# A change to a kernel

A Trainium2 kernel in Tile for eight cores. Each change is traced through the code before it is run; then its result is given, and at the end why.

## The inputs

From the reference program:

~~~python
D_MODEL = 1024
BATCH = 1
SEQ = 512
DEPTH = 1
GRID_W = 64
CTX_LEN = 256
F_GROUP_W = 128
F_WIDTH = D_MODEL // 2
F_GROUPS = F_WIDTH // F_GROUP_W
D_INNER = (3 * D_MODEL) // 2
SSD_HEAD_DIM = 64
SSD_HEADS = D_INNER // SSD_HEAD_DIM
SSD_GROUPS = 4
D_STATE = 128
CONV_W = 3
CHUNK = 128
CONV_CH = D_INNER + 2 * SSD_GROUPS * D_STATE
N_BRANCH = 2
P_IN = F_WIDTH + D_INNER + CONV_CH + 2 * SSD_HEADS + N_BRANCH * D_MODEL
N_EXPERTS = 16
EC_FACTOR = 2
EXPERT_FF = D_MODEL
N_MOD = 6
RMS_EPS = 1e-6
kernel_name = "hybrid_fnet_ssd_ec_moe_dit_block"
_drawn_inputs = setup_float32
def setup_float32(seed: int = 0) -> dict:
    key = jax.random.key(0)
    ks = jax.random.split(key, 32)
    nrm = lambda k, shape, s: jax.random.normal(k, shape, jnp.float32) * s
    L = DEPTH
    dt0 = jnp.exp(jax.random.uniform(ks[12], (L, 2, SSD_HEADS), jnp.float32, np.log(1e-3), np.log(1e-1)))
    return {
        'x': nrm(ks[0], (BATCH, SEQ, D_MODEL), 1.0),
        'c': nrm(ks[1], (BATCH, D_MODEL), 1.0),
        'ctx': nrm(ks[2], (BATCH, CTX_LEN, D_MODEL), 1.0),
        'c_ctx': nrm(ks[3], (D_MODEL,), 1.0),
        'w_mod': nrm(ks[4], (L, D_MODEL, N_MOD * D_MODEL), 0.5 * D_MODEL ** -0.5),
        'b_mod': nrm(ks[5], (L, N_MOD * D_MODEL), 0.02),
        'norm_mix_pre': 1.0 + nrm(ks[6], (L, D_MODEL), 0.05),
        'norm_mix_post': 1.0 + nrm(ks[7], (L, D_MODEL), 0.05),
        'norm_ffn_pre': 1.0 + nrm(ks[8], (L, D_MODEL), 0.05),
        'norm_ffn_post': 1.0 + nrm(ks[9], (L, D_MODEL), 0.05),
        'w_in': nrm(ks[10], (L, D_MODEL, P_IN), D_MODEL ** -0.5),
        'conv_w': nrm(ks[11], (L, CONV_W, CONV_CH), CONV_W ** -0.5),
        'conv_b': nrm(ks[13], (L, CONV_CH), 0.02),
        'dt_bias': dt0 + jnp.log(-jnp.expm1(-dt0)),
        'a_log': jnp.log(jax.random.uniform(ks[14], (L, 2, SSD_HEADS), jnp.float32, 1.0, 16.0)),
        'd_skip': 1.0 + nrm(ks[15], (L, SSD_HEADS), 0.1),
        'ssd_norm': 1.0 + nrm(ks[16], (L, D_INNER), 0.05),
        'w_fourier': nrm(ks[17], (L, F_WIDTH, D_MODEL), F_WIDTH ** -0.5),
        'w_ssd_out': nrm(ks[18], (L, D_INNER, D_MODEL), D_INNER ** -0.5),
        'b_gate': nrm(ks[19], (L, N_BRANCH, D_MODEL), 0.1),
        'w_out': nrm(ks[20], (L, D_MODEL, D_MODEL), D_MODEL ** -0.5),
        'w_router': nrm(ks[21], (L, D_MODEL, N_EXPERTS), D_MODEL ** -0.5),
        'w_e_gate': nrm(ks[22], (L, N_EXPERTS, D_MODEL, EXPERT_FF), D_MODEL ** -0.5),
        'w_e_up': nrm(ks[23], (L, N_EXPERTS, D_MODEL, EXPERT_FF), D_MODEL ** -0.5),
        'w_e_down': nrm(ks[24], (L, N_EXPERTS, EXPERT_FF, D_MODEL), EXPERT_FF ** -0.5),
    }
def setup_float32(seed=0):
    import zlib
    import numpy as np
    out = dict(_drawn_inputs(seed))
    spreads = {}
    factors = {'c_ctx': 2.756, 'norm_ffn_post': 3.822}
    for name, (base, spread) in spreads.items():
        noise = np.random.default_rng([zlib.crc32(name.encode()), seed]).standard_normal(out[name].shape)
        drawn = base * np.exp(spread * noise) if base else spread * noise
        out[name] = __import__('jax').numpy.asarray(drawn.astype(out[name].dtype))
    for name, factor in factors.items():
        out[name] = (out[name] * factor).astype(out[name].dtype)
    return out
def setup_inputs():
    return {k: jnp.asarray(v).astype(jnp.bfloat16) for k, v in setup_float32(0).items()}
~~~

## The kernel

This version passes the check below.

~~~python
import ml_dtypes
import numpy as np
import concourse.bass as bass
from concourse import mybir
F32 = mybir.dt.float32
F16 = mybir.dt.float16
BF = mybir.dt.bfloat16
ALU = mybir.AluOpType
ACTF = mybir.ActivationFunctionType
AX = mybir.AxisListType
ALL8 = (("core_a", "core_b", "hbm"))
GROUPS = [list(range(8))]
EPS = 1e-6
def input_shard_spec():
    return {
        "w_e_gate": (None, ALL8, None, None),
        "w_e_up": (None, ALL8, None, None),
        "w_e_down": (None, ALL8, None, None),
    }
def _consts():
    bf = ml_dtypes.bfloat16
    k = np.arange(128)[:, None]
    s = np.arange(128)[None, :]
    ident = (k == s)
    idb = np.concatenate([ident, np.full((128, 128), 1.0 / 1536)], axis=1).astype(bf)
    tri = np.concatenate([k <= s, k >= s, k > s, k < s, np.ones((128, 128)), ident], axis=1).astype(np.float16)
    pe0 = (k == (s % 64))
    pe1 = (k == (64 + s % 64))
    blk = ((k // 64) == (s // 64))
    jq = ((k % 64) == (np.arange(64)[None, :]))
    io = np.tile(np.arange(64)[None, :], (128, 2))
    s2 = ((k % 32) == np.arange(32)[None, :])
    ch = np.concatenate([pe0, pe1, blk, jq, io, s2], axis=1).astype(np.float16)
    n = np.arange(512)
    cs = (np.cos(2 * np.pi * ((n[:, None] * n[None, :]) % 512) / 512) / 16).astype(np.float16)
    ns = (-np.sin(2 * np.pi * ((n[:, None] * n[None, :]) % 512) / 512) / 16).astype(np.float16)
    seq = np.stack([cs.reshape(4, 128, 512), ns.reshape(4, 128, 512)]).transpose(2, 0, 1, 3).reshape(128, 4096)
    m = np.arange(128)
    cc = np.cos(2 * np.pi * ((m[:, None] * m[None, :]) % 128) / 128) / 16
    sc = np.sin(2 * np.pi * ((m[:, None] * m[None, :]) % 128) / 128) / 16
    fch = np.zeros((8, 128, 128), np.float16)
    for r in range(8):
        h = slice(64 * (r % 2), 64 * (r % 2) + 64)
        fch[r, :, :64] = cc[:, h]
        fch[r, :, 64:] = sc[:, h]
    sel = np.zeros((8, 80, 128), bf)
    own = np.zeros((8, 128, 8), np.float32)
    for r in range(8):
        for a in (0, 32, 64):
            sel[r, a + 2 * r, 0:64] = 1
            sel[r, a + 2 * r + 1, 64:128] = 1
        own[r, :, r] = 1
    f32c = np.concatenate([np.eye(128), (k % 64 == s % 64) / 1024.0, (np.arange(128) % 64)[:, None]], axis=1).astype(np.float32)
    return idb, tri, ch, seq, fch, sel, own, f32c
def kernel(tc, ins, outs):
    E_ = mybir.EngineType
    with tc.manual_schedule(engines={E_.PE, E_.Activation, E_.DVE, E_.SP}):
        _kernel(tc, ins, outs)
def _kernel(tc, ins, outs):
    nc = tc.nc
    out = outs[0]
    idb_n, tri_n, ch_n, seq_n, fch_n, sel_n, own_n, f32_n = _consts()
    idb_d = nc.inline_tensor(idb_n, name="idbc")
    tri_d = nc.inline_tensor(tri_n, name="tric")
    ch_d = nc.inline_tensor(ch_n, name="chc")
    seq_d = nc.inline_tensor(seq_n, name="seqc")
    fch_d = nc.inline_tensor(fch_n, name="fchc")
    sel_d = nc.inline_tensor(sel_n, name="selc")
    own_d = nc.inline_tensor(own_n, name="ownc")
    f32_d = nc.inline_tensor(f32_n, name="f32c")
    sy, ac, ve, gp, pe = nc.sync, nc.scalar, nc.vector, nc.gpsimd, nc.tensor
    with (
        tc.tile_pool(name="big", bufs=1) as bigp,
        tc.tile_pool(name="sb", bufs=1) as sb,
        tc.tile_pool(name="ps", bufs=1, space=bass.MemoryType.PSUM) as psp,
    ):
        slot = dict(
            xin="A", t1a="B", t1b="C", wmod="D", hT="E", win="F", scr="G", scr2="H", cv1="I",
            cv2="A", ws0="B", ws1="C", wo="D", gate0="G", up0="F", gate1="E", HF="H", down0="C",
            up1="A", down1="B", YE="I",
        )
        def big(name, shape, dt=BF):
            return bigp.tile(shape, dt, name=name, tag="big" + slot[name])
        cur = [sb]
        def T(name, shape, dt=F32, tag=None):
            return cur[0].tile(shape, dt, name=name, tag=tag or name)
        def P0(name, shape, dt=F32):
            return sb.tile(shape, dt, name=name, tag=name)
        def Wt(name, shape, dt=F32):
            return cur[0].tile(shape, dt, name=name, tag="w", bufs=7)
        def PS(name, shape, dt=F32, tag="pp", bufs=4):
            return psp.tile(shape, dt, name=name, tag=tag, bufs=bufs)
        def SM(name, shape, dt=F32):
            return psp.tile(shape, dt, name=name, tag="sm", bufs=2)
        def mm(o, l, r, start=True, stop=True, **kw):
            return pe.matmul(o, l, r, start=start, stop=stop, skip_group_check=True, **kw)
        def warm(n, x4=None):
            p = PS("warm", [128, 512], tag="yA", bufs=1)
            for _ in range(n):
                mm(p[:], IDB, x4 if x4 is not None else xo[:])
        def rpow(dst, src, scale=1.0):
            ac.activation(dst, src, ACTF.Ln, bias=epst[:, 0:1], scale=scale)
            ac.activation(dst, dst, ACTF.Exp, scale=-0.5)
        def exch(stream, moves, **kw):
            kind = kw.get("kind", "repeat")
            with tc.collective(replica_groups=GROUPS, shared_outs=[m[0] for m in moves], sems=len(moves), stream=stream) as cc:
                for sem, (d, s_, pat) in zip(cc.sems, moves):
                    cc.remote_dma_broadcast_einops(d, s_, remote_sem=sem, **{kind: pat})
                for sem, (d, s_, pat) in zip(cc.sems, moves):
                    cc.wait_inc(sem, 16, acquire=[d])
        ac.preload_act_table_set("natural_log_exp_and_others")
        epst = T("epst", [128, 1], F32)
        gp.memset(epst[:], EPS)
        xin = big("xin", [128, 6, 1024])
        t1s = [big("t1a", [128, 4, 768], F32), big("t1b", [128, 4, 768], F32)]
        wmod = big("wmod", [128, 6144])
        hT = big("hT", [128, 8, 768], F16)
        win = big("win", [128, 8, 1024])
        scr = big("scr", [128, 8192], F16)
        scr2 = big("scr2", [128, 8192], F16)
        cv1 = big("cv1", [128, 4096], F32)
        seqt = scr2[:, 0:4096].rearrange("p (a b c) -> p a b c", a=2, b=4)
        dU = scr2[:, 4096:7168].rearrange("p (d h c t) -> p d h c t", d=2, h=3, c=4)
        pvA = T("pvA", [128, 128], BF)
        cvr = T("cvr", [5, 512], BF)
        bgr = T("bgr", [2, 128], BF)
        gp.memset(cvr[:], 0.0)
        idb = T("idb", [128, 256], BF)
        trt = T("trt", [128, 768], F16)
        cht = T("cht", [128, 128 * 3 + 64 + 128 + 32], F16)
        f32t = T("f32t", [128, 257], F32)
        cTb = T("cTb", [128, 2, 8], BF)
        wm0 = wmod[:, 0:2048].rearrange("p (k n) -> p k n", k=8)
        wm1 = wmod[:, 2048:6144].rearrange("p (k n) -> p k n", k=8)
        xr = ins["x"][0].rearrange("(t p) d -> p t d", p=128)
        WM = ins["w_mod"][0].rearrange("(k p) n -> p k n", p=128)
        W = ins["w_in"][0].rearrange("(k p) n -> p k n", p=128)
        wdt = T("wdt", [128, 8, 2, 24], BF)
        sy.dma_start(cTb[:, 0, :], ins["c"][0, :].rearrange("(k p) -> p k", p=128), allow_slow_non_contiguous=True)
        sy.dma_start(cTb[:, 1, :], ins["c_ctx"][:].rearrange("(k p) -> p k", p=128), allow_slow_non_contiguous=True)
        sy.dma_start(xin[:, 0:2, :], xr[:, 0:2, :])
        sy.dma_start(idb[:], idb_d[:, :])
        sy.dma_start(xin[:, 2:4, :], xr[:, 2:4, :])
        sy.dma_start(f32t[:, 0:128], f32_d[:, 0:128])
        ps_ = sy.partition_id()
        gs_ = ps_ // 2
        sy.dma_start(wm0, WM[:, :, bass.ds(ps_ * 256, 256)])
        sy.dma_start(xin[:, 4:6, :], ins["ctx"][0].rearrange("(t p) d -> p t d", p=128))
        sy.dma_start(pvA[0:48, :], ins["b_mod"][0, :].rearrange("(a b) -> a b", b=128))
        sy.dma_start(pvA[48:56, :], ins["norm_mix_pre"][0, :].rearrange("(a b) -> a b", b=128))
        for i, nme in enumerate(["norm_mix_post", "norm_ffn_pre", "norm_ffn_post"]):
            sy.dma_start(pvA[56 + 8 * i : 64 + 8 * i, :], ins[nme][0, :].rearrange("(a b) -> a b", b=128))
        sy.dma_start(win[:, :, 512:640], W[:, :, bass.ds(gs_ * 128 + 3584, 128)])
        dbo = T("dbo", [128, 2, 3], BF)
        alo = T("alo", [128, 2, 3], BF)
        dso = T("dso", [128, 3], BF)
        pg_ = gp.partition_id()
        gg_ = pg_ // 2
        cw = ins["conv_w"][0]
        cbv = ins["conv_b"][:, :]
        for lo, n, o in ((0, 192, pg_ * 192), (256, 128, gg_ * 128 + 1536), (384, 128, gg_ * 128 + 2048)):
            gp.dma_start(cvr[0:3, lo : lo + n], cw[:, bass.ds(o, n)])
            gp.dma_start(cvr[3:4, lo : lo + n], cbv[:, bass.ds(o, n)])
        gp.dma_start(cvr[4:5, 0:128], ins["ssd_norm"][:, bass.ds(pg_ * 192 + 64, 128)])
        gp.dma_start(cvr[4:5, 192:256], ins["ssd_norm"][:, bass.ds(pg_ * 192, 64)])
        sy.dma_start(wdt[:].rearrange("p k a b -> p k (a b)"), W[:, :, 4608:4656])
        fch = T("fch", [128, 128], F16)
        selt = T("selt", [80, 128], BF)
        ownt = T("ownt", [128, 8], F32)
        xo = T("xo", [128, 512], BF)
        wr = T("wr", [128, 8, 16], BF)
        G = T("G", [128, 8, 2, 64], F32)
        YF = T("YF", [128, 8, 2, 64], F16)
        SSQ = T("SSQ", [128, 8, 64], F32)
        IDB, O15 = idb[:, 0:128], idb[:, 128:256]
        U, L, SL, SU, ONE, IDH = [trt[:, 128 * i : 128 * i + 128] for i in range(6)]
        PE0, PE1, BLK = [cht[:, 128 * i : 128 * i + 128] for i in range(3)]
        JQ = cht[:, 384:448]
        IOTA = cht[:, 448:576]
        S2 = cht[0:64, 576:608]
        IDF = f32t[:, 0:128]
        HSUM = f32t[:, 128:256]
        SLOT = f32t[:, 256:257]
        early = tc.tile_pool(name="early", bufs=1)
        cur[0] = early.__enter__()
        pid_v = ve.partition_id()
        sil = T("sil", [128, 2, 8], F32)
        ac.activation(sil[:], cTb[:], ACTF.Exp, scale=-1.0)
        ve.tensor_scalar(sil[:], sil[:], 1.0, None, ALU.add)
        ve.reciprocal(sil[:], sil[:])
        ve.tensor_tensor(sil[:], sil[:], cTb[:], ALU.mult)
        cs4 = T("cs4", [128, 8, 4], F16)
        silv = sil[:].rearrange("p c k -> p k c")
        ve.tensor_copy(cs4[:, :, 0:2], silv)
        ve.tensor_tensor(cs4[:, :, 2:4], silv, cs4[:, :, 0:2], ALU.subtract)
        ss = T("ss", [128, 6], F32)
        ss1 = T("ss1", [128, 1], F32)
        rs = T("rs", [128, 6], F32)
        pxs = {}
        rbt = []
        def sq(t):
            if t == 1:
                ve.tensor_tensor_reduce(scr[:, 1024:2048], xin[:, t, :], xin[:, t, :], 1.0, 0.0, ALU.mult, ALU.add, ss1[:])
                ac.copy(ss[:, 1:2], ss1[:])
                return
            ac.activation(scr[:, 0:1024], xin[:, t, :], ACTF.Square, accum_out=ss[:, t : t + 1])
        def tr(t):
            px = PS("hpx", [128, 8, 128], BF)
            for k in range(8):
                pe.transpose(px[:, k, :], xin[:, t, 128 * k : 128 * k + 128], IDB)
            pxs[t] = px
        def scale(t, between=None):
            rb = SM("rb", [128, 128])
            mm(rb[:], rs[:, t : t + 1].to_broadcast([128, 128]), IDF)
            rbs = T("rbs", [128, 6, 128]) if t == 0 else rbt[0]
            rbt.append(rbs)
            if between is not None:
                sq(between)
            ac.copy(rbs[:, t, :], rb[:])
            for a in range(2):
                ve.tensor_tensor(
                    t1s[a][:, :, 128 * t : 128 * t + 128],
                    pxs[t][:, 4 * a : 4 * a + 4, :],
                    rbs[:, t, :].unsqueeze(1).to_broadcast([128, 4, 128]),
                    ALU.mult,
                )
        for t in range(2):
            sq(t)
            tr(t)
        rpow(rs[:, 0:2], ss[:, 0:2], scale=1.0 / 1024)
        scale(0, between=2)
        scale(1, between=3)
        mp = PS("modps", [128, 2, 4], tag="yA", bufs=1)
        for b in range(2):
            for k in range(8):
                mm(mp[:, b, :], wm0[:, k, 128 * b : 128 * b + 128], cs4[:, k, :], start=(k == 0), stop=(k == 7))
        mloc = T("mloc", [128, 2, 2], F32)
        mlo = T("mlo", [128, 2, 2], F32)
        ve.tensor_copy(mlo[:], mp[:, :, 2:4])
        ve.tensor_tensor(mloc[:], mp[:, :, 0:2], mlo[:], ALU.add)
        mall = P0("mall", [128, 8, 4], F32)
        exch("x0", [(mall[:], mloc[:].rearrange("p a b -> p (a b)"), "R p f -> S p R f")])
        ve.tensor_copy(win[0:1, 0, 0:1], mloc[0:1, 0, 0:1])
        sy.dma_start(win[:, :, 0:192], W[:, :, bass.ds(ps_ * 192 + 2048, 192)])
        sy.dma_start(trt[:], tri_d[:, :])
        sy.dma_start(win[:, :, 192:384], W[:, :, bass.ds(ps_ * 192 + 512, 192)])
        sy.dma_start(dbo[:], ins["dt_bias"][0][:, bass.ds(ps_ * 3, 3)].partition_broadcast(128))
        sy.dma_start(alo[:], ins["a_log"][0][:, bass.ds(ps_ * 3, 3)].partition_broadcast(128))
        sy.dma_start(win[:, :, 640:768], W[:, :, bass.ds(gs_ * 128 + 4096, 128)])
        sy.dma_start(win[:, :, 384:512], W[:, :, bass.ds(gs_ * 128, 128)])
        sy.dma_start(dso[:], ins["d_skip"][0][bass.ds(ps_ * 3, 3)].partition_broadcast(128))
        sy.dma_start(wm1, WM[:, :, bass.ds(ps_ * 512 + 2048, 512)])
        sy.dma_start(bgr[:], ins["b_gate"][0].rearrange("a (b c) -> (a b) c", c=128)[bass.ds(ps_ * 2, 2), :])
        sy.dma_start(win[:, :, 768:1024], W[:, :, bass.ds(ps_ * 256 + 4656, 256)])
        sy.dma_start(fch[:], fch_d[bass.ds(ps_, 1), :, :].rearrange("a p f -> (a p) f"))
        sy.dma_start(scr2[:, 0:4096], seq_d[:, :])
        sy.dma_start(cht[:], ch_d[:, :])
        sy.dma_start(f32t[:, 128:257], f32_d[:, 128:257])
        sy.dma_start(selt[:], sel_d[bass.ds(ps_, 1), :, :].rearrange("a p f -> (a p) f"))
        sy.dma_start(ownt[:], own_d[bass.ds(ps_, 1), :, :].rearrange("a p f -> (a p) f"))
        for j in range(2):
            sy.dma_start(xo[64 * j : 64 * j + 64, :], ins["x"][0][bass.ds(ps_ * 64, 64), 512 * j : 512 * j + 512])
        sy.dma_start(wr[:], ins["w_router"][0].rearrange("(k p) n -> p k n", p=128))
        for t in (2, 3):
            tr(t)
        pv = P0("pv", [128, 128], F32)
        p_ = PS("pvps", [128, 80], BF, tag="yB", bufs=1)
        pe.transpose(p_[:], pvA[0:80, :], IDB[0:80, 0:80])
        ve.tensor_copy(pv[:, 0:80], p_[:])
        rpow(rs[:, 2:4], ss[:, 2:4], scale=1.0 / 1024)
        scale(2, between=4)
        scale(3, between=5)
        for t in (4, 5):
            tr(t)
        rpow(rs[:, 4:6], ss[:, 4:6], scale=1.0 / 1024)
        mods = P0("mods", [128, 48, 2], F32)
        ve.tensor_tensor(mods[:, 0:16, :], mall[:].rearrange("p r (b c) -> p (r b) c", c=2), pv[:, 0:16].unsqueeze(2).to_broadcast([128, 16, 2]), ALU.add)
        gx = P0("gx", [128, 8, 2], F32)
        ve.tensor_scalar(gx[:], mods[:, 8:16, :], 1.0, None, ALU.add)
        ve.tensor_tensor(gx[:], gx[:], pv[:, 48:56].unsqueeze(2).to_broadcast([128, 8, 2]), ALU.mult)
        CX, XX = (512, 768), (0, 512)
        cx, xx = slice(512, 768), slice(0, 512)
        wdo = T("wdo", [128, 8, 2, 3], BF)
        ve.tensor_copy(wdo[:], wdt[:, :, :, bass.ds(pid_v * 3, 3)])
        pvb = P0("pvb", [128, 24], F32)
        p2_ = PS("pvps2", [128, 24], BF, tag="yB", bufs=1)
        for i in range(4):
            pe.transpose(p2_[:, 6 * i : 6 * i + 5], cvr[:, 128 * i : 128 * i + 128], IDB[0:5, 0:5])
        warm(6, xin[:, 5, 0:512])
        def affine(k, r, i, onv):
            src = t1s[k // 4][:, k % 4, :]
            if onv:
                ve.tensor_scalar(hT[:, k, r], src[:, r], gx[:, k, i : i + 1], mods[:, k, i : i + 1], ALU.mult, ALU.add)
            else:
                ac.activation(hT[:, k, r], src[:, r], ACTF.Identity, bias=mods[:, k, i : i + 1], scale=gx[:, k, i : i + 1])
        for k in range(8):
            affine(k, xx, 0, k % 3 != 1)
        for i in range(4):
            ve.tensor_copy(pvb[:, 6 * i : 6 * i + 5], p2_[:, 6 * i : 6 * i + 5])
        for t in (4, 5):
            scale(t)
        def proj(blks, rng, tags=None):
            os_ = [PS("prj", [128, 512], tag=t, bufs=4 if t == "pp" else 1) for t in (tags or ["pp"] * len(blks))]
            n = rng[1] - rng[0]
            for k in range(8):
                for o, blk in zip(os_, blks):
                    mm(o[:, 0:n], win[:, k, 128 * blk : 128 * blk + 128], hT[:, k, rng[0] : rng[1]], start=(k == 0), stop=(k == 7))
            return os_
        def conv_a(o, j, np_, n, a_):
            P = slice(0, np_)
            ac.activation(a_, o[P, 0:n], ACTF.Identity, bias=pvb[P, 6 * j + 3 : 6 * j + 4], scale=pvb[P, 6 * j + 1 : 6 * j + 2])
        def conv_v(o, j, np_, nrow, rl, a_):
            P = slice(0, np_)
            w = lambda k: pvb[P, 6 * j + k : 6 * j + k + 1]
            av_ = a_.rearrange("p (r l) -> p r l", r=nrow)
            ov = o[P, 0 : nrow * rl].rearrange("p (r l) -> p r l", r=nrow)
            ve.scalar_tensor_tensor(av_[:, :, 1:rl], ov[:, :, 0 : rl - 1], w(0), av_[:, :, 1:rl], ALU.mult, ALU.add)
            ve.scalar_tensor_tensor(av_[:, :, 0 : rl - 1], ov[:, :, 1:rl], w(2), av_[:, :, 0 : rl - 1], ALU.mult, ALU.add)
        cv2 = big("cv2", [128, 4096], F32)
        aB, a0, a1 = cv1[:, 0:768], cv1[:, 768:1536], cv1[0:64, 1536:2304]
        aC, sz12 = cv1[:, 2304:2816], cv1[:, 2816:3328]
        sz0 = cv1[64:128, 3328:3840]
        z0p = cv2[64:128, 2048:2560]
        gT = cv2[:, 0:1024].rearrange("p (a q) -> p a q", a=2)
        szw12, szw0 = cv2[:, 1024:1536], cv2[64:128, 1536:2048]
        bT = T("bT", [128, 768], F16)
        cTt = T("cTt", [128, 512], F16)
        xs0 = T("xs0", [128, 768], F16)
        xs1 = T("xs1", [64, 768], F16)
        uT = T("uT", [128, 512], F16)
        dtp = T("dt", [128, 6, 6], F32)
        dtr = T("dtr", [128, 6, 6], F32)
        dte = T("dte", [128, 6, 6], F32)
        dt = dtp
        dtA = T("dtA", [128, 6, 6], F32)
        dth = T("dth", [128, 6, 6], F16)
        dtf = T("dtf", [128, 6, 6], F16)
        av = T("av", [128, 6], F32)
        dI = T("dI", [128, 3, 128], F16)
        def dtmm(t0, t1):
            dp = SM("dtps", [128, 4, 6])
            for t in range(t0, t1):
                for k in range(8):
                    mm(dp[:, t - t0, :], hT[:, k, 128 * t : 128 * t + 128], wdo[:, k, :, :].rearrange("p a b -> p (a b)"), start=(k == 0), stop=(k == 7))
            return dp
        def dtraw(dp, t0, t1):
            n = t1 - t0
            ve.tensor_tensor(dtr[:, t0:t1], dp[:, 0:n], dbo[:].rearrange("p a b -> p (a b)").unsqueeze(1).to_broadcast([128, n, 6]), ALU.add)
        def softp(t0, t1):
            ts = slice(t0, t1)
            ac.activation(dte[:, ts], dtr[:, ts], ACTF.Abs)
            ac.activation(dte[:, ts], dte[:, ts], ACTF.Exp, scale=-1.0)
            ac.activation(dte[:, ts], dte[:, ts], ACTF.Ln, bias=1.0)
        def dtfin(t0, t1):
            ts = slice(t0, t1)
            ve.scalar_tensor_tensor(dt[:, ts], dtr[:, ts], 0.0, dte[:, ts], ALU.max, ALU.add)
            ve.scalar_tensor_tensor(dtA[:, ts], dt[:, ts], -1.0, av[:].unsqueeze(1).to_broadcast([128, t1 - t0, 6]), ALU.mult, ALU.mult)
            ve.tensor_scalar(dth[:, ts], dtA[:, ts], -30000.0, None, ALU.max)
            ve.tensor_copy(dtf[:, ts], dt[:, ts])
        oB, o0 = proj((4, 0), XX)
        dpx = dtmm(0, 4)
        (o1,) = proj((1,), XX)
        for k in (1, 3, 5, 7):
            affine(k, cx, 1, True)
        ac.activation(av[:], alo[:].rearrange("p a b -> p (a b)"), ACTF.Exp)
        for k in (0, 2):
            affine(k, cx, 1, False)
        conv_a(oB, 2, 128, 512, aB[:, xx])
        dtraw(dpx, 0, 4)
        softp(0, 4)
        dtfin(0, 4)
        for k in (4, 6):
            affine(k, cx, 1, False)
        conv_v(oB, 2, 128, 8, 64, aB[:, xx])
        conv_a(o0, 0, 128, 512, a0[:, xx])
        ac.copy(z0p, o1[64:128, :])
        conv_a(o1, 1, 64, 512, a1[:, xx])
        dpc = dtmm(4, 6)
        (oBc,) = proj((4,), CX, ["yA"])
        (o0c,) = proj((0,), CX, ["yB"])
        (oC,) = proj((5,), XX)
        (o1c,) = proj((1,), CX)
        dtraw(dpc, 4, 6)
        softp(4, 6)
        dthc = dth[:, 0:4, :].rearrange("p c (d h) -> p d h c", d=2)
        for d, tri in ((0, U), (1, L)):
            gp.tensor_tensor(
                dU[:, d],
                tri.unsqueeze(1).unsqueeze(1).to_broadcast([128, 3, 4, 128]),
                dthc[:, d].unsqueeze(3).to_broadcast([128, 3, 4, 128]),
                ALU.mult,
            )
        dtfc = dtf[:, 0:4, :].rearrange("p c (d h) -> p d h c", d=2)
        eA = scr[:, 0:3072].rearrange("p (d h t) -> p d h t", d=2, h=3)
        E = scr[:, 3072:4608].rearrange("p (h t) -> p h t", h=3)
        Mm = scr[:, 4608:6144].rearrange("p (h t) -> p h t", h=3)
        WW = scr[:, 6144:7680].rearrange("p (h t) -> p h t", h=3)
        W2 = T("W2", [128, 3, 512], F16)
        for d, (tri, dst) in enumerate(((U, WW), (L, W2[:]))):
            gp.tensor_tensor(
                dst.rearrange("p h (c t) -> p h c t", c=4),
                tri.unsqueeze(1).unsqueeze(1).to_broadcast([128, 3, 4, 128]),
                dtfc[:, d].unsqueeze(3).to_broadcast([128, 3, 4, 128]),
                ALU.mult,
            )
        conv_v(o0, 0, 128, 8, 64, a0[:, xx])
        dtfin(4, 6)
        conv_a(oBc, 2, 128, 256, aB[:, cx])
        conv_a(o0c, 0, 128, 256, a0[:, cx])
        conv_a(oC, 3, 128, 512, aC)
        conv_v(o1, 1, 64, 8, 64, a1[:, xx])
        conv_v(oBc, 2, 128, 1, 256, aB[:, cx])
        conv_v(o0c, 0, 128, 1, 256, a0[:, cx])
        conv_a(o1c, 1, 64, 256, a1[:, cx])
        conv_v(oC, 3, 128, 8, 64, aC)
        conv_v(o1c, 1, 64, 1, 256, a1[:, cx])
        cumx = SM("cum", [128, 60])
        cum = cumx[:, 0:36].rearrange("p (a t h) -> p a t h", a=2, t=6)
        for q, (mat, d) in enumerate([(SL, 0), (SU, 1)]):
            v = slice(3 * d, 3 * d + 3)
            mm(cum[:, q], mat, dth[:, :, v], start=True, stop=False)
            tt, ts = (4, 5) if d == 0 else (5, 4)
            mm(cum[:, q, tt], ONE, dth[:, ts, v], start=False, stop=True)
        mm(cumx[:, 36:60].rearrange("p (d h c) -> p d h c", d=2, h=3), ONE, dthc)
        wstx = T("wst", [128, 60], F32)
        ac.activation(wstx[:], cumx[:], ACTF.Exp)
        wst = wstx[:, 0:36].rearrange("p (a t h) -> p a t h", a=2, t=6)
        dec = wstx[:, 36:60].rearrange("p (d h c) -> p d h c", d=2, h=3)
        ac.preload_act_table_set("silu_and_others")
        ve.tensor_tensor(wst, wst, dt[:].rearrange("p t (d h) -> p d t h", d=2), ALU.mult)
        ac.activation(bT[:], aB, ACTF.Silu)
        ac.activation(xs0[:], a0, ACTF.Silu)
        ac.activation(xs1[:], a1, ACTF.Silu)
        ac.activation(cTt[:], aC, ACTF.Silu)
        (o2,) = proj((2,), XX, ["yA"])
        (o3,) = proj((3,), XX, ["yB"])
        ac.activation(sz12, o2[:], ACTF.Silu)
        ac.activation(sz0, z0p, ACTF.Silu)
        bgp = SM("bgp", [128, 2], BF)
        pe.transpose(bgp[:], bgr[:], IDB[0:2, 0:2])
        bgc = P0("bgc", [128, 2], F32)
        ac.preload_act_table_set("exp_and_others")
        for h in range(3):
            ve.tensor_scalar(dI[:, h, :], IDH, dso[:, h : h + 1], None, ALU.mult)
        ve.tensor_scalar(bgc[:], bgp[:], 0.5, None, ALU.mult)
        bx = T("bx", [128, 6, 320], F16)
        btok, xtok = bx[:, :, 0:128], bx[:, :, 128:320]
        def tok(t):
            ts = slice(128 * t, 128 * t + 128)
            pt = PS("tps", [128, 320], F16)
            pe.transpose(pt[:, 0:128], bT[:, ts], IDH)
            pe.transpose(pt[:, 128:256], xs0[:, ts], IDH)
            pe.transpose(pt[:, 256:320], xs1[:, ts], IDH[0:64, 0:64])
            ve.tensor_copy(bx[:, t, :], pt[:])
        xw = T("xw", [128, 6, 2, 192], F16)
        def weigh(t0, t1, d, eng):
            eng.tensor_tensor(
                xw[:, t0:t1, d, :].rearrange("p t (h c) -> p t h c", h=3),
                xtok[:, t0:t1, :].rearrange("p t (h c) -> p t h c", h=3),
                wst[:, d, t0:t1, :].unsqueeze(3).to_broadcast([128, t1 - t0, 3, 64]),
                ALU.mult,
            )
        fl = "p c t -> p (c t)"
        def table(d, h):
            ab = SM("abc", [128, 512])
            if d < 2:
                mm(ab[:], ONE, dU[:, d, h].rearrange(fl))
                ac.activation(eA[:, d, h, :], ab[:], ACTF.Exp)
            else:
                mm(ab[:], SL, dU[:, 0, h].rearrange(fl), start=True, stop=False)
                mm(ab[:], SU, dU[:, 1, h].rearrange(fl), start=False, stop=True)
                ac.activation(E[:, h, :], ab[:], ACTF.Exp)
        gp.tensor_tensor(WW, WW, W2[:], ALU.add)
        table(0, 0)
        table(0, 1)
        ac.copy(uT[:], o3[:])
        tok(4)
        tok(5)
        weigh(4, 6, 0, ve)
        weigh(4, 6, 1, ve)
        for t in range(4):
            tok(t)
        table(0, 2)
        h0 = PS("h0", [128, 384])
        for i, t in enumerate((4, 5)):
            mm(h0[:], btok[:, t, :], xw[:, t].rearrange("p d c -> p (d c)"), start=(i == 0), stop=(i == 1))
        H = T("H", [128, 2, 4, 192], F16)
        ac.copy(H[:, 0, 0, :], h0[:, 0:192])
        ac.copy(H[:, 1, 3, :], h0[:, 192:384])
        pq = T("pq", [128, 4, 128], F16)
        pqp = SM("pqp", [128, 4, 128])
        for t in range(4):
            mm(pqp[:, t, :], uT[:, 128 * t : 128 * t + 128], fch[:])
        table(2, 0)
        mpx = PS("mpx", [128, 20], tag="yB", bufs=1)
        mp2 = mpx[:, 0:16].rearrange("p (a b) -> p a b", a=4)
        for b in range(4):
            for k in range(8):
                mm(mp2[:, b, :], wm1[:, k, 128 * b : 128 * b + 128], cs4[:, k, :], start=(k == 0), stop=(k == 7))
        weigh(0, 4, 0, ve)
        weigh(0, 4, 1, ve)
        ve.tensor_tensor(eA[:, 0], eA[:, 0], cTt[:].unsqueeze(1).to_broadcast([128, 3, 512]), ALU.mult)
        ml2 = T("ml2", [128, 4], F32)
        ml2b = T("ml2b", [128, 4], F32)
        ve.tensor_copy(ml2b[:], mp2[:, :, 2])
        ve.tensor_tensor(ml2[:], mp2[:, :, 0], ml2b[:], ALU.add)
        mall2 = P0("mall2", [128, 8, 4], F32)
        exch("x0b", [(mall2[:], ml2[:], "R p f -> S p R f")])
        sps_ = {}
        sbk = {}
        for c in (0, 3, 1, 2):
            sp_ = PS("stt", [128, 384])
            mm(sp_[:], btok[:, c, :], xw[:, c].rearrange("p d c -> p (d c)"))
            sps_[c] = sp_
        ac.copy(pq[:], pqp[:])
        for c in (3, 1, 2):
            sbk[c] = T("sbk%d" % c, [128, 192], F32)
            ac.copy(sbk[c][:], sps_[c][:, 192:384])
        table(2, 1)
        table(2, 2)
        cbp = PS("cbp", [128, 512], tag="yA", bufs=1)
        for c in range(4):
            cs_ = slice(128 * c, 128 * c + 128)
            mm(cbp[:, cs_], bT[:, cs_], cTt[:, cs_])
        cbs = scr[:, 7680:8192]
        ac.copy(cbs, cbp[:])
        table(1, 0)
        table(1, 1)
        yB = PS("yB", [128, 512], tag="yB", bufs=1)
        fp = yB[0:64, :]
        for t in range(4):
            mm(fp, pq[:, t, 0:64], seqt[:, 0, t, :], start=(t == 0), stop=False)
            mm(fp, pq[:, t, 64:128], seqt[:, 1, t, :], start=False, stop=(t == 3))
        table(1, 2)
        yf = T("yf", [128, 2, 512], F16)
        ac.copy(yf[0:64, 1, :], fp)
        htm = T("htm", [128, 3, 64], F32)
        for i in range(3):
            c = 3 - i
            for h in range(3):
                hs = slice(64 * h, 64 * h + 64)
                ve.scalar_tensor_tensor(H[:, 0, i + 1, hs], H[:, 0, i, hs], dec[:, 0, h, i : i + 1], sps_[i][:, hs], ALU.mult, ALU.add)
            gp.tensor_tensor(htm[:], H[:, 1, c, :].rearrange("p (h k) -> p h k", h=3), dec[:, 1, :, c : c + 1].to_broadcast([128, 3, 64]), ALU.mult)
            gp.tensor_tensor(H[:, 1, c - 1, :], htm[:].rearrange("p h k -> p (h k)"), sbk[c][:], ALU.add)
        ve.tensor_tensor(E, E, WW, ALU.mult)
        ve.tensor_tensor(Mm, E, cbs.unsqueeze(1).to_broadcast([128, 3, 512]), ALU.mult)
        ve.tensor_tensor(eA[:, 1], eA[:, 1], cTt[:].unsqueeze(1).to_broadcast([128, 3, 512]), ALU.mult)
        ve.tensor_scalar(szw12, sz12, pvb[:, 4:5], None, ALU.mult)
        ve.tensor_scalar(szw0, sz0, pvb[64:128, 10:11], None, ALU.mult)
        yA = PS("yA", [128, 512], tag="yA", bufs=1)
        def yo(c, h):
            cs_ = slice(128 * c, 128 * c + 128)
            return (yB[64:128, cs_], yA[0:64, cs_], yA[64:128, cs_])[h]
        def yhead(heads):
            for h in heads:
                hs = slice(64 * h, 64 * h + 64)
                for c in range(4):
                    cs_ = slice(128 * c, 128 * c + 128)
                    mm(yo(c, h), xtok[:, c, hs], Mm[:, h, cs_], start=(c == 0), stop=False)
                    mm(yo(c, h), xtok[:, c, hs], dI[:, h, :], start=False, stop=False)
        def yoff(heads):
            for h in heads:
                hs = slice(64 * h, 64 * h + 64)
                for c in (1, 2, 0, 3):
                    cs_ = slice(128 * c, 128 * c + 128)
                    mm(yo(c, h), H[:, 0, c, hs], eA[:, 0, h, cs_], start=False, stop=False)
                    mm(yo(c, h), H[:, 1, c, hs], eA[:, 1, h, cs_], start=False, stop=True)
        yhead((1, 2, 0))
        yoff((1, 2))
        yoff((0,))
        ve.tensor_tensor(yf[:, 0, :], yA[:], szw12, ALU.mult)
        ve.tensor_tensor(yf[64:128, 1, :], yB[64:128, :], szw0, ALU.mult)
        exch("x1", [(YF[:], yf[:], "R p a (S q) -> S p R a q")], kind="rearrange")
        ws = [big("ws0", [128, 8, 1024]), big("ws1", [128, 8, 1024])]
        wo_ = big("wo", [128, 8, 1024])
        so = ins["w_ssd_out"][0].rearrange("(r c) n -> c r n", c=192)
        for h in range(2):
            hr = slice(4 * h, 4 * h + 4)
            sy.dma_start(ws[0][:, hr], so[64:192, hr])
        sy.dma_start(ws[1][0:64], ins["w_fourier"][0].rearrange("(r c) n -> c r n", c=64))
        sy.dma_start(ws[1][64:128], so[0:64])
        def wl(w_, src, gate, *rows):
            for k0, k1 in rows:
                if gate is not None:
                    ve.tensor_copy(w_[0:1, k0, 0:1], gate)
                sy.dma_start(w_[:, k0:k1, :], src[:, k0:k1, :])
        kp = lambda a: a.rearrange("(k p) n -> p k n", p=128)
        wos = kp(ins["w_out"][0])
        wsrc = lambda nm, e: kp(ins["w_e_" + nm][0, e])
        wl(wo_, wos, None, (0, 4), (4, 6))
        wl(wo_, wos, yf[64:65, 1, 0:1], (6, 8))
        wg = [big("gate0", [128, 8, 1024])]
        wl(wg[0], wsrc("gate", 0), yf[64:65, 1, 0:1], (0, 2), (2, 4))
        (o6,) = proj((6,), XX)
        ac.activation(gT[:, 0, :], o6[:], ACTF.Tanh, bias=bgc[:, 0:1], scale=0.5)
        gp.tensor_scalar(gT[:, 0, :], gT[:, 0, :], 0.5, 0.5, ALU.mult, ALU.add)
        y2 = T("y2", [128, 2, 512], BF)
        ve.tensor_tensor(y2[:, 0, :], yA[:], sz12, ALU.mult)
        ve.tensor_tensor(y2[64:128, 1, :], yB[64:128, :], sz0, ALU.mult)
        ac.activation(y2[:, 0, :], y2[:, 0, :], ACTF.Square)
        ac.activation(y2[64:128, 1, :], y2[64:128, 1, :], ACTF.Square)
        (o7,) = proj((7,), XX)
        ac.activation(gT[:, 1, :], o7[:], ACTF.Tanh, bias=bgc[:, 1:2], scale=0.5)
        gp.tensor_scalar(gT[:, 1, :], gT[:, 1, :], 0.5, 0.5, ALU.mult, ALU.add)
        exch("xg", [(G[:], gT, "R p a (S q) -> S p R a q")], kind="rearrange")
        sqp = PS("sqp", [128, 512])
        mm(sqp[:], O15, y2[:, 0, :], start=True, stop=False)
        mm(sqp[:], O15[64:128, :], y2[64:128, 1, :], start=False, stop=True)
        ssq = T("ssq", [128, 512], F32)
        ac.copy(ssq[:], sqp[:])
        ac.preload_act_table_set("natural_log_exp_and_others")
        exch("x1b", [(SSQ[:], ssq[:], "R p (S q) -> S p R q")], kind="rearrange")
        gc = P0("gc", [128, 4, 8], F32)
        ve.tensor_tensor(mods[:, 16:48, 0], mall2[:].rearrange("p r b -> p (r b)"), pv[:, 16:48], ALU.add)
        ve.tensor_tensor(gc[:, 0], mods[:, 16:24, 0], pv[:, 56:64], ALU.mult)
        ve.tensor_scalar(gc[:, 1], mods[:, 32:40, 0], 1.0, None, ALU.add)
        ve.tensor_tensor(gc[:, 1], gc[:, 1], pv[:, 64:72], ALU.mult)
        ve.tensor_copy(gc[:, 2], mods[:, 24:32, 0])
        ve.tensor_tensor(gc[:, 3], mods[:, 40:48, 0], pv[:, 72:80], ALU.mult)
        gch = P0("gch", [128, 2, 32], F16)
        gcf = gc[:].rearrange("p g k -> p (g k)")
        ve.tensor_copy(gch[:, 0, :], gcf)
        ve.tensor_tensor(gch[:, 1, :], gcf, gch[:, 0, :], ALU.subtract)
        gtp = SM("gtp", [64, 128], F16)
        pe.transpose(gtp[:], gch[:].rearrange("p a b -> p (a b)"), IDH)
        gtr = P0("gtr", [64, 128], F16)
        ve.tensor_copy(gtr[:], gtp[:])
        wu = [big("up0", [128, 8, 1024])]
        wg.append(big("gate1", [128, 8, 1024]))
        gate1 = ssq[0:1, 0:1]
        wl(wg[0], wsrc("gate", 0), gate1, (4, 8))
        wl(wu[0], wsrc("up", 0), gate1, (0, 4), (4, 8))
        wl(wg[1], wsrc("gate", 1), gate1, (0, 2), (2, 4))
        early.__exit__(None, None, None)
        late = tc.tile_pool(name="late", bufs=1, reuse_waits="tile")
        cur[0] = late.__enter__()
        sps = PS("sps", [128, 8, 64], tag="yA", bufs=1)
        fps = PS("fps", [128, 8, 64], tag="yB", bufs=1)
        for n in range(8):
            ns = slice(128 * n, 128 * n + 128)
            for r in range(8):
                mm(fps[:, n, :], ws[1][0:64, r, ns], YF[0:64, r, 1, :], start=(n == 0 and r == 0), stop=(r == 7))
        GB = T("GB", [128, 4, 512], F32)
        for n in range(8):
            ns = slice(128 * n, 128 * n + 128)
            for r in range(8):
                mm(sps[:, n, :], ws[0][:, r, ns], YF[:, r, 0, :], start=(n == 0 and r == 0), stop=False)
        for n in range(8):
            ns = slice(128 * n, 128 * n + 128)
            for r in range(8):
                mm(sps[:, n, :], ws[1][64:128, r, ns], YF[64:128, r, 1, :], start=False, stop=(r == 7))
        rss = P0("rss", [128, 64], F32)
        ve.tensor_reduce(rss[:], SSQ[:].rearrange("p r q -> p q r"), axis=AX.X, op=ALU.add)
        rpow(rss[:], rss[:])
        for g in range(4):
            gbp = PS("gbp", [128, 4, 128])
            for k in range(8):
                j = k // 4
                i = 8 * g + k
                mm(gbp[64 * j : 64 * j + 64, k % 4, :], S2[:, i : i + 1].to_broadcast([64, 64]), gtr[:])
            ac.copy(GB[:, g, :], gbp[:].rearrange("p a b -> p (a b)"))
        Gv = G[:].rearrange("p r a q -> p (r a) q")
        gr = Wt("gr", [128, 8, 64], F32)
        m1 = Wt("m1", [128, 8, 64], F32)
        m2 = Wt("m2", [128, 8, 64], F32)
        mg = Wt("mg", [128, 8, 64], F16)
        ve.tensor_tensor(m2[:], fps[:], Gv[:, 0:8, :], ALU.mult)
        ve.tensor_tensor(gr[:], Gv[:, 8:16, :], rss[:].unsqueeze(1).to_broadcast([128, 8, 64]), ALU.mult)
        xps = PS("xps", [128, 512])
        for a in range(2):
            ks = slice(4 * a, 4 * a + 4)
            ve.tensor_tensor(m1[:, ks], sps[:, ks], gr[:, ks], ALU.mult)
            ve.tensor_tensor(mg[:, ks], m1[:, ks], m2[:, ks], ALU.add)
            for k in range(4 * a, 4 * a + 4):
                for j in range(2):
                    mm(xps[64 * j : 64 * j + 64, :], mg[:, k, :], wo_[:, k, 512 * j : 512 * j + 512], start=(k == 0), stop=(k == 7))
        def rownorm(src, nm):
            sqj = cur[0].tile([128, 512], BF, name="sqj" + nm, tag="sqj", bufs=2)
            s_ = T("ssr" + nm, [128, 1], F32)
            ac.activation(sqj[:], src, ACTF.Square, accum_out=s_[:])
            p = SM("nps", [128, 1])
            mm(p[:], HSUM, s_[:])
            r_ = T("rsr" + nm, [128, 1], F32)
            rpow(r_[:], p[:])
            return r_
        tx = Wt("tx", [128, 512], F32)
        r1 = rownorm(xps[:], "1")
        ve.tensor_tensor(tx[:], xps[:], GB[:, 0, :], ALU.mult)
        h1t = T("h1t", [128, 512], F32)
        ve.scalar_tensor_tensor(h1t[:], tx[:], r1[:, 0:1], xo[:], ALU.mult, ALU.add)
        th = Wt("th", [128, 512], F32)
        h2 = Wt("h2", [128, 512], F32)
        r2 = rownorm(h1t[:], "2")
        ve.tensor_tensor(th[:], h1t[:], GB[:, 1, :], ALU.mult)
        ve.scalar_tensor_tensor(h2[:], th[:], r2[:, 0:1], GB[:, 2, :], ALU.mult, ALU.add)
        h2h = T("h2h", [128, 512], F16)
        h2l = T("h2l", [128, 512], F16)
        ac.copy(h2h[:], h2[:])
        wl(wg[1], wsrc("gate", 1), h2h[0:1, 0:1], (4, 6))
        ve.tensor_tensor(h2l[:], h2[:], h2h[:], ALU.subtract)
        h2T = T("h2T", [128, 2, 4, 128], F16)
        htp = [PS("htp", [128, 4, 128], F16), PS("htp", [128, 4, 128], F16)]
        for a, hs_ in enumerate((h2h, h2l)):
            for c in range(4):
                pe.transpose(htp[a][:, c, :], hs_[:, 128 * c : 128 * c + 128], IDH)
        ac.copy(h2T[:, 0], htp[0][:])
        ve.tensor_copy(h2T[:, 1], htp[1][:])
        lg = SM("lg", [128, 16])
        for dup in range(2):
            n_ = 0
            for a in range(2):
                for k in range(8):
                    mm(lg[64 * dup : 64 * dup + 64, :], h2T[:, a, k % 4, 64 * (k // 4) : 64 * (k // 4) + 64], wr[:, k, :], start=(n_ == 0), stop=(n_ == 15))
                    n_ += 1
        warm(3)
        nmx = T("nmx", [128, 1], F32)
        ve.tensor_reduce(nmx[:], lg[:], axis=AX.X, op=ALU.max, negate=True)
        ex = T("ex", [128, 16], F32)
        esum = T("esum", [128, 1], F32)
        ac.activation(ex[:], lg[:], ACTF.Exp, bias=nmx[:, 0:1], accum_out=esum[:])
        ve.reciprocal(esum[:], esum[:])
        ve.tensor_scalar(ex[:], ex[:], esum[:, 0:1], None, ALU.mult)
        e3 = T("e3", [64, 96], BF)
        gp.memset(e3[:], 0.0)
        er = T("er", [64, 2, 16], F32)
        ve.tensor_copy(e3[:, 0:16], ex[0:64, :])
        ve.tensor_tensor(er[:, 0], ex[0:64, :], e3[:, 0:16], ALU.subtract)
        ve.tensor_copy(e3[:, 32:48], er[:, 0])
        ve.tensor_tensor(e3[:, 64:80], er[:, 0], e3[:, 32:48], ALU.subtract)
        afp = SM("afp", [80, 64], BF)
        pe.transpose(afp[:], e3[:, 0:80], IDB[0:64, 0:64])
        afl = T("afl", [80, 64], BF)
        ve.tensor_copy(afl[:], afp[:])
        warm(2)
        HF = big("HF", [128, 8192], F16)
        H2 = HF[:, 0:4096].rearrange("p (r f) -> p r f", r=8)
        AF = T("AF", [80, 8, 64], BF)
        AD = T("AD", [128, 8, 16], F32)
        exch("x2a", [(AF[:], afl[:], "R p f -> S p R f"), (AD[:], ex[:], "R p f -> S p R f")])
        wl(wg[1], wsrc("gate", 1), afl[0:1, 0:1], (6, 8))
        wu.append(big("up1", [128, 8, 1024]))
        wl(wu[1], wsrc("up", 1), afl[0:1, 0:1], (0, 4), (4, 6))
        exch("x2", [(H2, h2h[:], "R p f -> S p R f")])
        abp = [PS("abp", [128, 512]), PS("abp", [128, 512])]
        for a in abp:
            mm(a[:], selt[:], AF[:].rearrange("p a b -> p (a b)"))
        warm(8)
        atk = T("atk", [128, 8], F32)
        ve.tensor_copy(atk[0:64, :], AD[0:64, :, bass.ds(pid_v * 2, 1)].rearrange("p r a -> p (r a)"))
        ve.tensor_copy(atk[64:128, :], AD[64:128, :, bass.ds(pid_v * 2 + 1, 1)].rearrange("p r a -> p (r a)"))
        ntk = T("ntk", [128, 4], F32)
        ve.tensor_scalar(ntk[:], atk[:, 4:8], -1.0, None, ALU.mult)
        rk = T("rk", [128, 4], F32)
        rk2 = T("rk2", [128, 4], F32)
        jk = HF[:, 4096:6144].bitcast(BF).rearrange("p (r f) -> p r f", r=4)
        jk2 = HF[:, 6144:8192].bitcast(BF).rearrange("p (r f) -> p r f", r=4)
        for r in range(4):
            ve.tensor_scalar(jk[:, r], abp[0][:], atk[:, r : r + 1], 0.0, ALU.is_gt, ALU.add, accum_out=rk[:, r : r + 1])
        for r in range(4):
            ac.activation(jk2[:, r], abp[1][:], ACTF.Sign, bias=ntk[:, r : r + 1], accum_out=rk2[:, r : r + 1])
        ac.preload_act_table_set("silu_and_others")
        rkh = T("rkh", [128, 8], F16)
        ve.tensor_copy(rkh[:, 0:4], rk[:])
        ve.tensor_scalar(rkh[:, 4:8], rk2[:], 0.5, 255.5, ALU.mult, ALU.add)
        gate3 = rkh[0:1, 0:1]
        wl(wu[1], wsrc("up", 1), gate3, (6, 8))
        wd = [big("down0", [128, 8, 1024]), big("down1", [128, 8, 1024])]
        for e in range(2):
            for c in (slice(0, 512), slice(512, 1024)):
                ve.tensor_copy(wd[e][0:1, 0, c.start : c.start + 1], gate3)
                sy.dma_start(wd[e][:, :, c], wsrc("down", e)[:, :, c])
        RK = T("RK", [128, 8, 8], F16)
        exch("x3", [(RK[:], rkh[:], "R p f -> S p R f")])
        rdp = SM("rdp", [128, 2, 8])
        mm(rdp[:, 0, :], PE0, rkh[:])
        mm(rdp[:, 1, :], PE1, rkh[:])
        warm(5)
        rds = T("rds", [128, 8, 2], F16)
        ve.tensor_copy(rds[:], rdp[:].rearrange("p e r -> p r e"))
        D = T("D", [128, 8, 2, 64], F16)
        iov = IOTA.rearrange("p (e s) -> p e s", e=2).unsqueeze(1)
        for r0, r1_ in ((0, 4), (4, 8)):
            ve.tensor_tensor(
                D[:, r0:r1_],
                iov.to_broadcast([128, r1_ - r0, 2, 64]),
                rds[:, r0:r1_].unsqueeze(3).to_broadcast([128, r1_ - r0, 2, 64]),
                ALU.is_equal,
            )
        xe = [PS("xe0", [128, 4, 128]), PS("xe1", [128, 4, 128])]
        for r in range(8):
            for k in range(4):
                for j in range(2):
                    js = slice(64 * j, 64 * j + 64)
                    mm(xe[j][:, k, :], H2[js, r, 128 * k : 128 * k + 128], D[js, r].rearrange("p e s -> p (e s)"), start=(k == 0 and r == 0), stop=(r == 7))
        xT = T("xT", [128, 8, 128], F16)
        ve.tensor_copy(xT[:, 0:4, :], xe[0][:])
        ac.copy(xT[:, 4:8, :], xe[1][:])
        ath = T("ath", [128, 8], F16)
        gp.tensor_copy(ath[:], atk[:])
        adp = SM("adp", [128, 2])
        atm = T("atm", [128, 8, 2], F16)
        gp.memset(atm[:], 0.0)
        gp.tensor_copy(atm[0:64, :, 0], ath[0:64, :])
        gp.tensor_copy(atm[64:128, :, 1], ath[64:128, :])
        for r in range(8):
            mm(adp[:], D[:, r].rearrange("p e s -> p (e s)"), atm[:, r, :], start=(r == 0), stop=(r == 7))
        asl = T("asl", [128, 1], F32)
        ve.tensor_copy(asl[0:64, :], adp[0:64, 0:1])
        ve.tensor_copy(asl[64:128, :], adp[64:128, 1:2])
        rko = T("rko", [128, 8], F32)
        rkm = T("rkm", [128, 8, 8], F32)
        ve.tensor_tensor(rkm[:], RK[:], ownt[:].unsqueeze(1).to_broadcast([128, 8, 8]), ALU.mult)
        ve.tensor_reduce(rko[:], rkm[:], axis=AX.X, op=ALU.add)
        lr = Wt("lr", [128, 8, 128], F16)
        gp.tensor_tensor(lr[:], BLK.unsqueeze(1).to_broadcast([128, 8, 128]), rko[:].unsqueeze(2).to_broadcast([128, 8, 128]), ALU.mult)
        ye = T("ye", [128, 1024], BF)
        YE = big("YE", [128, 8, 1024])
        def up_proj(w_, e):
            p = PS("pgu", [128, 8, 64])
            for f in range(8):
                for k in range(8):
                    mm(p[:, f, :], w_[e][:, k, 128 * f : 128 * f + 128], xT[:, k, 64 * e : 64 * e + 64], start=(k == 0), stop=(k == 7))
            return p
        def hidden(pg, pu, e):
            sg = Wt("sg%d" % e, [128, 8, 64], F32)
            ac.activation(sg[:], pg[:], ACTF.Silu)
            hd = T("hd%d" % e, [128, 8, 64], BF)
            ve.tensor_tensor(hd[:], sg[:], pu[:], ALU.mult)
            return hd
        pg0 = up_proj(wg, 0)
        pu0 = up_proj(wu, 0)
        hd0 = hidden(pg0, pu0, 0)
        pg1 = up_proj(wg, 1)
        pu1 = up_proj(wu, 1)
        hd1 = hidden(pg1, pu1, 1)
        hds = (hd0, hd1)
        ac.preload_act_table_set("natural_log_exp_and_others")
        ytb = {}
        def down(e, h):
            yt = PS("yt", [128, 4, 64])
            for c in range(4):
                for k in range(8):
                    mm(yt[:, c, :], wd[e][:, k, 512 * h + 128 * c : 512 * h + 128 * c + 128], hds[e][:, k, :], start=(k == 0), stop=(k == 7))
            b = T("ytb%d%d" % (e, h), [128, 4, 64], BF)
            (ac.copy if h == 0 else ve.tensor_copy)(b[:], yt[:])
            ytb[e, h] = b
        def send(e, h):
            es = slice(64 * e, 64 * e + 64)
            tp = PS("ytp", [128, 512], BF)
            for c in range(4):
                pe.transpose(tp[es, 128 * c : 128 * c + 128], ytb[e, h][:, c, :], IDB)
            cuts = ((0, 256), (256, 512)) if e and h else ((0, 512),)
            for n, (c0, c1) in enumerate(cuts):
                o = ye[es, 512 * h + c0 : 512 * h + c1]
                if h == 0 or n:
                    ve.tensor_scalar(o, tp[es, c0:c1], asl[es, 0:1], None, ALU.mult)
                else:
                    ac.activation(o, tp[es, c0:c1], ACTF.Copy, scale=asl[es, 0:1])
                exch("x4%d%d%d" % (e, h, n), [(YE[es, :, 512 * h + c0 : 512 * h + c1], o, "R p f -> S p R f")])
        down(0, 0)
        down(0, 1)
        send(0, 0)
        ohp = PS("ohp", [128, 8, 64], tag="yA", bufs=1)
        for r in range(8):
            mm(ohp[:, r, :], lr[:, r, :], JQ)
        oh = T("oh", [128, 8, 64], BF)
        ve.tensor_scalar(oh[:], ohp[:], SLOT, None, ALU.is_equal)
        down(1, 0)
        send(0, 1)
        down(1, 1)
        send(1, 0)
        send(1, 1)
        fo = PS("fo", [128, 512], tag="yB", bufs=1)
        for j, c0, c1 in ((0, 0, 512), (1, 0, 256), (1, 256, 512)):
            for r in range(8):
                mm(fo[64 * j : 64 * j + 64, c0:c1], oh[:, r, :], YE[:, r, 512 * j + c0 : 512 * j + c1], start=(r == 0), stop=(r == 7))
        fm = Wt("fm", [128, 512], F32)
        r3 = rownorm(fo[:], "3")
        ve.tensor_tensor(fm[:], fo[:], GB[:, 3, :], ALU.mult)
        fin = T("fin", [128, 512], BF)
        ve.scalar_tensor_tensor(fin[:], fm[:], r3[:, 0:1], h1t[:], ALU.mult, ALU.add)
        FO = HF[:, 4096:8192].bitcast(BF).rearrange("p (r f) -> p r f", r=8)
        exch("x5", [(FO, fin[:], "R p f -> S p R f")])
        ov = out[0].rearrange("(r q) (j c) -> j q r c", q=64, j=2)
        sy.dma_start(ov[0], FO[0:64])
        ac.dma_start(ov[1], FO[64:128])
        late.__exit__(None, None, None)
~~~

## The check

Each version is built for the chip and then run in the instruction-level simulator with its race detector on. The run must end, and the outputs must be finite and agree with the reference within bounds. A version can fail by a data race, a semaphore race, a deadlock, NaN or inf, wrong values, a read of memory that it has not written, or a refusal by the build. The simulator fills memory that was never written with NaN and refuses most reads of bytes that still belong to an earlier tile. Tile gives a tile its slot at its first write; tiles of one tag take their slots in the order in which the code first writes them, while other ready work may be reordered; a deadlock over slots is found when the kernel is built. The race detector takes semaphore waits and drains, with what follows from them, as order. Queue order serves between TensorE's matmuls and transposes, except in the row-tile case below; on another engine it does not order a compute instruction's write after an earlier compute instruction's read, whatever the distance. It also counts as data races, when nothing orders them, two engines on one PSUM bank and 32-partition quadrant, reads included; two matmuls from different row tiles of one tiling mode into one bank and quadrant; and two Pool instructions in which different Q7 cores both read or both write the same 16 partitions, the cores being counted from each operand's start partition. A wait on an engine's compute instruction covers its earlier compute instructions. Most reads of SBUF or PSUM bytes last written under another tensor's name are refused, padding included.

## Change 1, to the kernel above

~~~diff
--- before.py
+++ after.py
@@ -706,12 +706,12 @@
         ac.copy(h2T[:, 0], htp[0][:])
         ve.tensor_copy(h2T[:, 1], htp[1][:])
         lg = SM("lg", [128, 16])
-        for dup in range(2):
-            n_ = 0
-            for a in range(2):
-                for k in range(8):
-                    mm(lg[64 * dup : 64 * dup + 64, :], h2T[:, a, k % 4, 64 * (k // 4) : 64 * (k // 4) + 64], wr[:, k, :], start=(n_ == 0), stop=(n_ == 15))
-                    n_ += 1
+        n_ = 0
+        for a in range(2):
+            for k in range(8):
+                lt = h2T[:, a, k % 4, 64 * (k // 4) : 64 * (k // 4) + 64]
+                mm(lg[:], lt.unsqueeze(1).to_broadcast([128, 2, 64]), wr[:, k, :], start=(n_ == 0), stop=(n_ == 15))
+                n_ += 1
         warm(3)
         nmx = T("nmx", [128, 1], F32)
         ve.tensor_reduce(nmx[:], lg[:], axis=AX.X, op=ALU.max, negate=True)
@@ -802,11 +802,6 @@
         gp.memset(atm[:], 0.0)
         gp.tensor_copy(atm[0:64, :, 0], ath[0:64, :])
         gp.tensor_copy(atm[64:128, :, 1], ath[64:128, :])
-        for r in range(8):
-            mm(adp[:], D[:, r].rearrange("p e s -> p (e s)"), atm[:, r, :], start=(r == 0), stop=(r == 7))
-        asl = T("asl", [128, 1], F32)
-        ve.tensor_copy(asl[0:64, :], adp[0:64, 0:1])
-        ve.tensor_copy(asl[64:128, :], adp[64:128, 1:2])
         rko = T("rko", [128, 8], F32)
         rkm = T("rkm", [128, 8, 8], F32)
         ve.tensor_tensor(rkm[:], RK[:], ownt[:].unsqueeze(1).to_broadcast([128, 8, 8]), ALU.mult)
@@ -828,6 +823,11 @@
             ve.tensor_tensor(hd[:], sg[:], pu[:], ALU.mult)
             return hd
         pg0 = up_proj(wg, 0)
+        for r in range(8):
+            mm(adp[:], D[:, r].rearrange("p e s -> p (e s)"), atm[:, r, :], start=(r == 0), stop=(r == 7))
+        asl = T("asl", [128, 1], F32)
+        ve.tensor_copy(asl[0:64, :], adp[0:64, 0:1])
+        ve.tensor_copy(asl[64:128, :], adp[64:128, 1:2])
         pu0 = up_proj(wu, 0)
         hd0 = hidden(pg0, pu0, 0)
         pg1 = up_proj(wg, 1)
@@ -867,9 +867,10 @@
         ve.tensor_scalar(oh[:], ohp[:], SLOT, None, ALU.is_equal)
         down(1, 0)
         send(0, 1)
+        send(1, 0)
         down(1, 1)
-        send(1, 0)
         send(1, 1)
+        warm(7)
         fo = PS("fo", [128, 512], tag="yB", bufs=1)
         for j, c0, c1 in ((0, 0, 512), (1, 0, 256), (1, 256, 512)):
             for r in range(8):
~~~

### Trace

1. The diff, hunk by hunk.
   - Hunk 1: the router logits `lg` (tag `sm`) go from two 64-partition groups of 16 matmuls to one 128-partition group of 16. The stationary operand is `lt.unsqueeze(1).to_broadcast([128, 2, 64])`.
   - Hunks 2 and 3: the eight `adp` matmuls (tag `sm`), tile `asl` and its two DVE copies move from before `rko` to after `up_proj(wg, 0)`.
   - Hunk 4: `send(1, 0)` moves ahead of `down(1, 1)` (tag `pp`, streams `x4..`), and `warm(7)` (tag `yA`) is added before `fo` (tag `yB`).

2. Logit values. `lt` is `h2T[:, a, k % 4, 64*(k//4) : +64]`, shape [128, 64]. With the broadcast, columns 0-63 and 64-127 are the same 64 tokens. First trip: n_=0, a=0, k=0, tokens in columns 0:64 of block 0, start True. Middle trip: n_=8, a=1, k=0, the low half `h2l`, start False. Last trip: n_=15, a=1, k=7, block 3, columns 64:128, stop True. Each row of `lg` sums the same 16 products as before in the same order, so partitions 64-127 equal 0-63. The two halves must agree because `ex[0:64]` feeds `e3` and the whole of `ex` feeds `AD`; they do.

3. Accumulation bits. The first matmul clears the bank over the quadrants written, and the Trainium skill's PSUM page says this clears the whole 2 KiB bank. Previously two groups in different quadrants each cleared their own. Now one clear covers all four quadrants and 15 matmuls add to [128, 16]. No other group lives in that slot. Closed.

4. Is the new stationary operand legal? Its partitions come from dim 0, 128 rows; the later dims are [0, 2] and [1, 64], both element steps inside one partition, 128 columns in all. That matches `lg[:]` with 128 partitions, and the moving `wr[:, k, :]` is [128, 16] BF against an F16 stationary, a pair the old lines also used. Zero-step stationaries exist already: `rs[:, t : t + 1].to_broadcast([128, 128])` and `S2[:, i : i + 1].to_broadcast([64, 64])`. Those have two dims; every printed stationary is two-dimensional, and `D[:, r].rearrange("p e s -> p (e s)")` is flattened first. A three-dimensional one is new. Moving operands already take more dims, as in `dth[:, :, v]` and `dthc`. With 128 non-fp32 columns, fast weight load also becomes eligible, described on the TensorE page as four chunks of 32 columns. Chunks 0-31 and 32-63 lie in copy one, the other two in copy two, so none straddles the step of zero. Whether the builder flattens or refuses three dims is not printed; no rule on the page forbids it. Some doubt remains here.

5. Readers of `lg`. `ve.tensor_reduce(nmx[:], lg[:]...)` then `ac.activation(ex[:], lg[:], ..., bias=nmx[:, 0:1])`: the second needs `nmx`, so DVE and ACT never share the bank. Between matmuls and readers sits a true dependency. `warm(3)` writes tag `yA`, another bank. Nothing changed.

6. The `adp` move, slots. First writes under `sm` with two slots run: `lg`, `afp`, `rdp`, `adp`, then `nps` of `rownorm(fo[:], "3")`. With the move the order is the same, since no `SM` tile is first written between the old and new places. `adp` takes the slot of `afp`, last read by the copy into `afl`; that is long finished. The accumulator has its own bank, and `pgu` tiles are in `pp`, so `up_proj` clears cannot touch it.

7. The `adp` move, data. `D` is written by the two DVE `is_equal` operations before `xe`. `atm` is written by Pool's memset and two copies, still earlier in the code. `asl` is first written by `ve.tensor_copy(asl[0:64, :], adp[0:64, 0:1])` and first read in `send(0, 0)`, which comes later. Could a name be unbound? `asl` is assigned at function level before `send` is called, so no.

8. Does the move make a cycle? PE order: `xe`, `pg0` (needs `xT`, gate 0), `adp` (needs `D`, `atm`), `pu0`. DVE order: `xT` copy, `rkm`, `rko`, two `asl` copies, then the multiply in `hidden`. `rkm` waits for `RK` from `x3`; its sender `rkh` was written before. `asl` waits for `adp`; `adp` waits for nothing that DVE does after `rko`. `lr` on Pool needs `rko`, which no longer stands behind `asl`. No cycle.

9. Hunk 4, PE. New order: `down(1,0)`, `send(0,1)`, `send(1,0)`, `down(1,1)`, `send(1,1)`. `send(1,0)` reads `ytb[1, 0]`, set by `down(1, 0)` in Python, so the dictionary key exists. The transposes wait for `ac.copy` into `ytb10`, which ACT has before the `send(0,1)` scaling, so nothing waits backwards.

10. Hunk 4, `pp` slots. First writes: `yt00`, `yt01`, `ytp00`, `yt10`, `ytp01`, `ytp10`, `yt11`, `ytp11`. Four slots: `ytp01` needs a slot such as that of `yt00`, read by ACT earlier; `ytp10` that of `yt01`, read by DVE earlier; `yt11` that of `ytp00`, read by DVE in `send(0,0)`; `ytp11` that of `yt10`, read by ACT before. Every needed reader precedes in its queue. No deadlock.

11. Streams. Sends were issued (0,0), (0,1), (1,0), (1,1) and still are; only a `down` moved between them. Each has its own stream and semaphore, and every core runs the same order. The `YE` regions are disjoint: `es` half, columns 0:512 and 512:1024, the latter cut into 512:768 and 768:1024 in `send(1, 1)`. The semaphore suspicion ends there.

12. `warm(7)`. It takes tag `yA`, one buffer, last held by `ohp`. `ohp` is read by `ve.tensor_scalar(oh[:], ohp[:], SLOT, ...)`, earlier on DVE, and Tile holds the new tile until that release. The operands are `IDB` and `xo[:]`, both in the `sb` pool, written by DMA and still alive after `early` closes. The output [128, 512] F32 is exactly one bank, start True each time, unread. `fo` sits in `yB`, so it is untouched.

13. Weighing. The moves keep data order and stream order, and the logits keep their sums. The riskiest new access is the three-dimensional stationary with a zero step; the dim-0 partition rule and the 128-column count support it. The forecast is a pass, with a build refusal of that operand as the main remaining risk.

Verdict before the run: it passes the check (chance of passing: 79 in 100).

### Result

The version was refused by the build.

~~~text
AssertionError: matmul: the stationary operand (lhsT) lowers to [[1024, 128], [0, 2], [1, 64]], which must be a [K, M] pattern with exactly one free dimension (got 3 dims including the partition dim); slice or rearrange lhsT so its free dims merge (the compiler back end: "RHS AP can only have one free dimension")
~~~

## Why change 1 failed

Another version passed the same check. Against the failing version:

~~~diff
--- before.py
+++ after.py
@@ -706,12 +706,12 @@
         ac.copy(h2T[:, 0], htp[0][:])
         ve.tensor_copy(h2T[:, 1], htp[1][:])
         lg = SM("lg", [128, 16])
-        n_ = 0
-        for a in range(2):
-            for k in range(8):
-                lt = h2T[:, a, k % 4, 64 * (k // 4) : 64 * (k // 4) + 64]
-                mm(lg[:], lt.unsqueeze(1).to_broadcast([128, 2, 64]), wr[:, k, :], start=(n_ == 0), stop=(n_ == 15))
-                n_ += 1
+        for dup in range(2):
+            n_ = 0
+            for a in range(2):
+                for k in range(8):
+                    mm(lg[64 * dup : 64 * dup + 64, :], h2T[:, a, k % 4, 64 * (k // 4) : 64 * (k // 4) + 64], wr[:, k, :], start=(n_ == 0), stop=(n_ == 15))
+                    n_ += 1
         warm(3)
         nmx = T("nmx", [128, 1], F32)
         ve.tensor_reduce(nmx[:], lg[:], axis=AX.X, op=ALU.max, negate=True)
~~~

The message names the stationary operand of a matmul: it lowers to `[[1024, 128], [0, 2], [1, 64]]`, while a [K, M] pattern with exactly one free dimension is required. The operand comes from `mm(lg[:], lt.unsqueeze(1).to_broadcast([128, 2, 64]), wr[:, k, :], ...)`. `lt` is `h2T[:, a, k % 4, 64 * (k // 4) : 64 * (k // 4) + 64]`: `h2T` is [128, 2, 4, 128], so a partition row holds 1024 elements and 64 of them are taken at step 1. The `unsqueeze` and broadcast put a dimension of step 0 and count 2 in front. Merging `[0, 2]` with `[1, 64]` would need the outer step to be 64; it is 0, so two free dimensions remain beside the partition one, three in all. The first of the 16 matmuls already has this form.

The repair restores the loop over `dup`, whose stationary operand is the plain slice, `[[1024, 128], [1, 64]]`, written twice into `lg[64 * dup : 64 * dup + 64, :]`. That removes the illegal operand itself and does not merely silence the check.

The deciding rule comes from the message. The other moves of change 1 stay in the version that passed.

On a chip. The build refuses this version, so no program exists and nothing reaches a chip.

The trace in hindsight. Step 4 went wrong. It noted that "A three-dimensional one is new" and then leaned on "no rule on the page forbids it", though it added "Some doubt remains here". Its fast-weight-load argument about chunks of 32 columns bears on speed and values, not on whether the operand is accepted. Step 13 leaned on the dim-0 partition rule and the 128-column count, and the operand met both and was still refused.

The printed code gave the warning. Stationary slices of multi-dimensional tiles keep one free dimension, and `D[:, r].rearrange("p e s -> p (e s)")`, the stationary operand of the `adp` matmuls, is flattened explicitly. The zero-step cases `rs[:, t : t + 1].to_broadcast([128, 128])` and `S2[:, i : i + 1].to_broadcast([64, 64])` have a single free dimension. Working out step times count, 64 against 0, would have shown that this one cannot merge. That step's remark about moving operands such as `dthc` concerned the other operand.

Step 13 did name the build refusal as the main remaining risk.

To carry over. When a change broadcasts or reshapes a matmul's stationary operand, write out its lowered [step, count] pairs and check that the free ones merge into one; a step of 0 in front of a run of 64 does not.
